# A change to a kernel

A Trainium2 kernel in raw Bass. Each change is traced through the code before it is run; then its result is given, and at the end why.

## The inputs

From the reference program:

~~~python
D_MODEL = 1024
BATCH = 1
SEQ = 256
DEPTH = 2
GRID_W = 64
CTX_LEN = 256
N_EVEN = (DEPTH + 1) // 2
N_ODD = DEPTH // 2
D_FF = 4 * D_MODEL
N_MOD = 6
EPS = 1e-6
F32 = jnp.float32
MLA_HEADS = 8
MLA_NOPE = 64
MLA_ROPE = 32
MLA_V = 64
MLA_QK = MLA_NOPE + MLA_ROPE
MLA_Q_RANK = 3 * D_MODEL // 8
MLA_KV_RANK = D_MODEL // 4
ROPE_THETA = 10000.0
Q_BLOCK = 128
GLA_HEADS = 4
GLA_DK = 64
GLA_DV = 128
GLA_GATE_RANK = 16
GLA_GATE_NORM = 16.0
GLA_CHUNK = 64
GDN_HEADS = 8
GDN_DK = 64
GDN_DV = 128
GDN_CONV = 3
GDN_CHUNK = 64
EVEN_SPLITS = (MLA_Q_RANK, MLA_KV_RANK, MLA_ROPE,
               GLA_HEADS * GLA_DK, GLA_HEADS * GLA_DK, GLA_HEADS * GLA_DV, GLA_HEADS * GLA_DV,
               2 * GLA_GATE_RANK)
EVEN_IN = 2240
MIX_WIDTH = MLA_HEADS * MLA_V + GLA_HEADS * GLA_DV
GDN_QKV = 2 * GDN_HEADS * GDN_DK + GDN_HEADS * GDN_DV
ODD_SPLITS = (GDN_QKV, GDN_HEADS * GDN_DV, 2 * GDN_HEADS, 2 * GDN_HEADS)
ODD_IN = 3104
GDN_WIDTH = GDN_HEADS * GDN_DV
ATT_HEADS = 8
def setup_inputs(seed=0):
    out = dict(first_inputs(seed))
    for name, value in second_inputs(seed + 1).items():
        if name != "x":
            out[name + "_2"] = value
    return out
def setup_inputs(seed=0):
    import zlib
    import numpy as np
    out = dict(_drawn_inputs(seed))
    spreads = {}
    factors = {'mla_q_norm': 8.0,
     'mla_kv_norm': 5.23,
     'gla_gate_bias': 3.865,
     'gla_o_norm': 3.458,
     'gdn_o_norm': 2.942,
     'conv_b_2': 25.657,
     'b_igate_2': 64.0,
     'attn_out_norm_2': 8.026,
     'mlstm_out_norm_2': 14.235}
    for name, (base, spread) in spreads.items():
        noise = np.random.default_rng([zlib.crc32(name.encode()), seed]).standard_normal(out[name].shape)
        drawn = base * np.exp(spread * noise) if base else spread * noise
        out[name] = jnp.asarray(drawn.astype(out[name].dtype))
    for name, factor in factors.items():
        out[name] = (out[name] * factor).astype(out[name].dtype)
    return out
~~~

## The kernel

This version passes the check below. Parts that the changes do not touch are left out, as marked.

~~~python
import math
from contextlib import ExitStack
import numpy as np
import concourse.bass as bass
from concourse import mybir
F32 = mybir.dt.float32
F32R = mybir.dt.float32r
I32 = mybir.dt.int32
U32 = mybir.dt.uint32
ALU = mybir.AluOpType
ACT = mybir.ActivationFunctionType
AX = mybir.AxisListType
ds = bass.ds
P = 128
D = 1024
KD = D // P
TL = 256
TC = 256
TA = TL + TC
EPS = 1e-6
PANEL = 2048
PC = PANEL // KD
# ... lines 23 to 33 left out
D_FF = 4096
# ... lines 35 to 50 left out
    early = [
        ("gla_f", P), ("gla_b", P), ("kpe_swap", P), ("chunk_start", TA),
        ("mla_q", TL), ("mla_qc", 1), ("kr_cos", TL), ("kr_sin", TL), ("gate_up", 4 * P), ("gate_bias", 4),
    ]
    late = [("rot", P), ("lev_f", LEVELS * 64), ("lev_b", LEVELS * 64), ("eye64", 64), ("causal", 2 * TL), ("invf", 1)]
    out, dram, shared = {}, 0, sum(w for _, w in common)
# ... lines 57 to 67 left out
    mlp = [PANEL] * (2 * D_FF // PC)
# ... lines 69 to 91 left out
    rot = np.zeros((P, P))
# ... lines 93 to 131 left out
        at, _, width = SMALL[name]
# ... lines 133 to 224 left out
        self.sem, self.n = sem, 0
    def then(self, eng, ins):
        self.n += 1
        ins.then_inc(self.sem, 1)
        eng.wait_ge(self.sem, self.n)
class Program:
    def __init__(self, nc, ctx, panels, rows, conditions, small, xin, pos, out):
        self.nc, self.ctx = nc, ctx
        self.suffix = ""
        self.panels, self.rows, self.conditions = panels, rows, conditions
# ... lines 235 to 241 left out
        self.xT = self.sb("x_features", [P, KD, TA])
# ... lines 243 to 248 left out
        self.dve_chain = Chain(self.sem("vector_step"))
# ... lines 250 to 255 stand in the diff
        self.split_next = {"act": 0, "dve": 0}
        self.block = None
# ... lines 258 to 260 left out
    def sb(self, name, shape, dt=F32, ctx=None):
        return (ctx or self.ctx).enter_context(self.nc.sbuf_tensor(name + self.suffix, shape, dt))
    def sem(self, name):
        return self.nc.alloc_semaphore(name=name + self.suffix)
    def c(self, name):
        _, at, width = SMALL[name]
        return self.cst[:, at:at + width]
    def take(self, count, sem, per_panel, first=0):
# ... lines 269 to 297 left out
    def split_upto(self, which, eng, m):
        while self.split_next[which] <= m:
            (self.split_act if which == "act" else self.split_dve)(eng, self.split_next[which])
            self.split_next[which] += 1
    def presplit(self, count=2):
        @self.block.scalar
        def _(act):
            self.split_upto("act", act, self.m + count - 1)
        @self.block.vector
        def _(dve):
            self.split_upto("dve", dve, self.m + count - 1)
# ... lines 309 to 321 left out
        def _(sp):
            n = self.streamed
            while n < RAW:
                sp.dma_start(self.raw[:, n, :], self.panels[n, :, :]).then_inc(self.landed[n], 16)
                n += 1
            turns = (total - n) // RAW
            with sp.Fori(0, turns) as q:
                for s in range(n, n + RAW):
                    sp.wait_ge(self.w_split, q * (2 * RAW) + 2 * (s - RAW + 1))
                    sp.dma_start(self.raw[:, s % RAW, :],
                                 self.panels[ds(q * RAW + s, 1), :, :].rearrange("a p n -> p (a n)")
                                 ).then_inc(self.landed[s % RAW], 16)
            for n in range(n + turns * RAW, total):
                sp.wait_ge(self.w_split, 2 * (n - RAW + 1))
                sp.dma_start(self.raw[:, n % RAW, :], self.panels[n, :, :]).then_inc(self.landed[n % RAW], 16)
        self.streamed = total
    def silu(self, name, source, cond, loads=True):
        landed, ready = self.sem(f"{name}_landed"), self.sem(f"{name}_ready")
# ... lines 340 to 344 left out
            def _(act):
                load(act)
# ... lines 347 to 359 left out
        silu, done, out = self.sem(f"{name}_condition_ready"), self.sem(f"{name}_products"), self.sem(f"{name}_ready")
# ... lines 361 to 367 left out
            def _(act):
                for w in ready:
                    act.wait_ge(*w)
                nc.scalar.activation(cols[:].rearrange("p v k -> p (v k)"), self.c("cond"), ACT.Silu).then_inc(silu, 1)
        def finish():
            @self.block.tensor
            def _(pe):
                pe.wait_ge(silu, 1)
                for g in range(FIRST // GROUP):
                    pe.wait_ge(landed[g], 16)
                    for k in range(KD):
                        last = nc.tensor.matmul(self.ps[:, bank, 2 * g:2 * g + 2], buf[:, 2 * g, k * P:(k + 1) * P],
                                                cols[:, 0:2, k], start=(k == 0), stop=(k == KD - 1))
                last.then_inc(done, 1)
        def row_products(dve, groups):
            for g in groups:
                if g == 0:
                    for w in rows_ready:
                        dve.wait_ge(*w)
                dve.wait_ge(landed[g], 16)
                row = buf[:, 2 * g + 1, :]
                for v in range(2):
                    if 2 * g + v:
                        dve.wait_ge(dots, 2 * g + v)
                    nc.vector.scalar_tensor_tensor(
                        row if v else self.scratch[:], row, 1.0, self.cond[v][:], ALU.mult, ALU.mult,
                        accum_out=mod[:, 2 * g + 1, v:v + 1]).then_inc(dots, 1)
# ... lines 395 to 409 left out
        done = self.sem(f"{name}_row_products")
# ... lines 411 to 413 left out
        def _(pool):
            for w in free:
                pool.wait_ge(*w)
            for i, (at, _, _, _, _) in enumerate(rows):
                if i >= nb:
                    pool.wait_ge(done, products[i - nb])
                pool.dma_start(buffers[i % nb], self.rows[at, :, :]).then_inc(landed[i % nb], 16)
# ... lines 421 to 443 left out
    def rstd(self, tmp, name, src, src_ready, groups, n, dim, matrix, bank=0, squares=None,
# ... lines 445 to 452 left out
        sq_ready, summed, root_ready, ready = (
            self.sem(f"{name}_{s}") for s in ("squares_ready", "summed", "root_ready", "rstd_ready"))
        nbanks = (g + per_bank - 1) // per_bank
        sums = self.ps[:, bank:bank + nbanks, :].rearrange("p b n -> p (b n)")[:, 0:g * n]\
            .rearrange("p (g n) -> p g n", n=n)
        @self.block.scalar
        def _(act):
            for b in range(nb):
# ... lines 461 to 466 left out
                nc.scalar.activation(squares[:, b, :], src[:, b, :], ACT.Square).then_inc(sq_ready, 1)
# ... lines 468 to 471 left out
            nc.scalar.activation(root[:], sums, first, bias=self.c("eps"), scale=1.0 / dim).then_inc(root_ready, 1)
# ... lines 473 to 476 left out
        def _(pe):
            for i, blocks in enumerate(groups):
                for b in blocks:
                    pe.wait_ge(sq_ready, b + 1)
                    last = nc.tensor.matmul(sums[:, i, :], matrix, squares[:, b, :],
                                            start=(b == blocks[0]), stop=(b == blocks[-1]))
            last.then_inc(summed, 1)
        @self.block.vector
        def _(dve):
            if meanwhile is not None:
                meanwhile(dve, sq_ready)
            if g == 1:
# ... lines 489 to 494 stand in the diff
        h_ready, ready = self.sem(f"{name}_high_ready"), self.sem(f"{name}_split_ready")
        @self.block.scalar
        def _(act):
            for k in range(nb):
                act.wait_ge(a_ready, k + 1 if counts is None else counts[k])
                nc.scalar.activation(high[:, k, :], a[:, k, :], ACT.Copy).then_inc(h_ready, 1)
        @self.block.vector
        def _(dve):
            for k in range(nb):
                dve.wait_ge(h_ready, k + 1)
                nc.vector.tensor_tensor(low[:, k, :], a[:, k, :], high[:, k, :].bitcast(F32),
                                        ALU.subtract).then_inc(ready, 1)
        return [(ready, nb)]
    def norm_modulate(self, name, weight, mod, nv, shift, scale, n, high, low, ready, bank=0, work=None,
                      scaled_x=None, split_first=2):
        nc = self.nc
        self.presplit(split_first)
        with ExitStack() as tmp:
            x = self.xT[:, :, 0:n]
            gain = self.sb(f"{name}_gain", [P, KD, nv], ctx=tmp)
            scaled, normed, high_ready, split = (self.sem(f"{name}_{s}") for s in (
# ... lines 516 to 535 left out
            def _(dve):
                for w in r_ready:
                    dve.wait_ge(*w)
                for step in range(KD + 1):
                    k = step
                    if k < KD:
                        dve.wait_ge(scaled, k + 1)
                        nc.vector.tensor_tensor(t[:, k, :], t[:, k, :], r[:, 0, :],
                                                ALU.mult).then_inc(normed, 1)
                    k = step - 1
                    if k >= 0:
# ... lines 547 to 551 left out
                        last.then_inc(split, 1)
            @self.block.scalar
            def _(act):
                for k in range(KD):
                    act.wait_ge(normed, k + 1)
                    for v in range(nv):
                        last = nc.scalar.activation(part(high, k, v), part(t, k, v), ACT.Identity,
                                                    bias=mod[:, shift + k, v:v + 1])
                    last.then_inc(high_ready, 1)
        self.presplit(2)
        return [(split, KD)]
    def modulate(self, name, weight, mod, nv, shift, scale, n, high, low, r, r_ready, t, mod_step=None, early=False,
                 meanwhile=None):
        nc, half = self.nc, n // nv
        x = self.xT[:, :, 0:n]
# ... lines 567 to 573 stand in the diff
            def _(dve):
                def gains():
                    if mod_step is not None:
                        mod_step(dve)
                    nc.vector.scalar_tensor_tensor(gain[:], mod[:, scale:scale + KD, 0:nv], 1.0,
                                                   spread(weight, 2, nv), ALU.add, ALU.mult).then_inc(gain_ready, 1)
# ... lines 580 to 586 stand in the diff
                def low_part(k):
                    dve.wait_ge(high_ready, k + 1)
                    nc.vector.tensor_tensor(low[:, k, :], t[:, k, :], high[:, k, :].bitcast(F32),
                                            ALU.subtract).then_inc(split, 1)
                if not early:
# ... lines 592 to 594 left out
                if early:
# ... lines 596 to 598 left out
                    meanwhile(dve)
                    self.split_upto("dve", dve, self.m + 1)
                    dve.wait_ge(normed, KD)
                    gains()
                lag = 1 if early else 2
                for step in range(KD + lag):
# ... lines 605 to 612 stand in the diff
            def _(act):
                if early:
                    self.split_upto("act", act, self.m + 1)
                act.wait_ge(gain_ready, 1)
                for step in range(KD + 1):
# ... lines 618 to 632 stand in the diff
               banks=(0, 1, 2, 3), after=(), beside=None, rising=False, prior=None, info=None, carry=True, first_out=None):
        nc, nb = self.nc, len(banks)
        done = self.sem(f"{name}_products")
        out = {e: self.sem(f"{name}_out_{e}") for e in sorted(set(engines))}
        ms = self.take(panels, done, per_panel)
        self.ends[ms[-1]] = (done, nblocks)
# ... lines 639 to 647 left out
        def _(pe):
            for w in x_ready if not rising else []:
                pe.wait_ge(*w)
            for q in range(nblocks):
# ... lines 652 to 662 left out
                product(q, m, self.ps[:, banks[q % nb], :]).then_inc(done, 1)
# ... lines 664 to 683 left out
        def _(act):
            take_out("act", act)
        @self.block.vector
        def _(dve):
            take_out("dve", dve)
        return [(out[e], sum(w == e for w in who)) for e in out]
    def features(self, high, low, n, nk, offset, order=None):
# ... lines 691 to 722 left out
    def feed_forward(self, name, chunks, gated, n, high, low, a_ready, y, y_free, beside=None):
# ... lines 724 to 728 left out
        sums = self.ps[:, 4:8, :].rearrange("p b (o n) -> p (b o) n", n=n) if keep else None
        up_done, down_done, r_ready, h_ready, hh_ready, hid_ready, y_ready = (
# ... lines 731 to 739 left out
        for kind, c, u in kinds:
            if kind == "up":
                m_of[kind, c, u] = self.take(1, up_done, 1, c * ups + u)[0]
# ... lines 743 to 748 stand in the diff
        hh = self.sb(f"{name}_hidden_h", [P, per, 2, n], F32R, ctx=tmp)
        hl = self.sb(f"{name}_hidden_l", [P, per, 2, n], F32R, ctx=tmp)
        ps = self.ps
        def pe_up(pe, cs, q=None):
            c = cs if q is None else q * per + cs
            for u in range(ups):
# ... lines 755 to 758 left out
                for b in range(2):
                    if cs == 0 and u == 0 and b == 0:
                        self.operand_wait = lambda k: pe.wait_ge(a_ready[0][0], k + 1)
# ... lines 762 to 767 left out
        def open_sums(pe):
            zero, any_rows = self.c("causal")[0:1, TL:TL + P], self.cst[0:1, 0:512]
            for b in (5, 6, 7, 4):
                if b == 4:
                    pe.wait_ge(a_ready[0][0], 1)
                nc.tensor.matmul(ps[:, b, :], zero, any_rows, start=True, stop=False)
        def pe_down_kept(pe, cs, q=None):
# ... lines 775 to 778 left out
            for o in range(KD):
                last = self.product3(sums[:, o, :],
                                     lambda k: self.wh[:, m % 2, k * D + o * P:k * D + (o + 1) * P],
# ... lines 782 to 787 stand in the diff
            m = m_of["down", cs, 0]
            self.wait_split(pe, m, q)
            pe.wait_ge(hid_ready, c + 1)
            for g in range(4):
                if cs > 0 or g >= 2:
                    pe.wait_ge(y_ready, c * 4 + (g - 1))
# ... lines 794 to 798 left out
                last.then_inc(down_done, 1)
        def act_up(act, cs, q=None):
# ... lines 801 to 805 left out
        def act_high(act, cs, q=None):
            c = cs if q is None else q * per + cs
            act.wait_ge(h_ready, c + 1)
            if cs >= per:
                act.wait_ge(down_done, c * signals + signals * (1 - per))
            nc.scalar.activation(hh[:, cs % per], hid[:], ACT.Copy).then_inc(hh_ready, 1)
        def dve_up(dve, cs, q=None):
# ... lines 813 to 822 left out
        def dve_low(dve, cs, q=None):
# ... lines 824 to 827 left out
        def dve_add(dve, cs, q=None, groups=range(4)):
# ... lines 829 to 849 left out
        def step(which, up, high_or_low, add, rows=lambda eng, point: None):
# ... lines 851 to 872 left out
        def _(pe):
            if keep:
                open_sums(pe)
            pe_up(pe, 0)
            def body(pe, cs, q):
                pe_up(pe, cs + 1, q)
                pe_down(pe, cs, q)
            turn(body, pe)
            pe_down(pe, chunks - 1)
        @self.block.scalar
        def _(act):
            self.split_upto("act", act, first + ups)
            act_up(act, 0)
            act_high(act, 0)
            turn(step("act", act_up, act_high, None), act)
            self.split_next["act"] = last_m + 1
        @self.block.vector
        def _(dve):
# ... lines 891 to 898 left out
            else:
                body = step("dve", dve_up, dve_low, add, beside)
                for c in range(chunks - 1):
                    body(dve, c, None)
            if not keep:
                dve_add(dve, chunks - 1)
# ... lines 905 to 919 stand in the diff
                        x, y[:, k, v * half:(v + 1) * half], mod[:, gate + k, v:v + 1], x, ALU.mult, ALU.add)
                last.then_inc(ready, 1)
        return [(ready, KD)]
# ... lines 923 to 927 left out
    high = pr.sb(f"{name}_h", [P, KD, n], F32R, ctx=scope)
    low = pr.sb(f"{name}_l", [P, KD, n], F32R, ctx=scope)
    h_ready, l_ready = pr.sem(f"{name}_high_ready"), pr.sem(f"{name}_split_ready")
    @pr.block.scalar
    def _(act):
        for k in range(KD):
            for w in ready(k) if callable(ready) else ready if k == 0 else []:
                act.wait_ge(*w)
            nc.scalar.activation(high[:, k, :], a[:, k, :], ACT.Copy).then_inc(h_ready, 1)
    @pr.block.vector
    def _(dve):
        for k in range(KD):
            dve.wait_ge(h_ready, k + 1)
            nc.vector.tensor_tensor(low[:, k, :], a[:, k, :], high[:, k, :].bitcast(F32),
                                    ALU.subtract).then_inc(l_ready, 1)
    return high, low, [(l_ready, KD)]
def spread(ap, axis, n):
    shape = list(ap.shape)
    shape.insert(axis, n)
    return ap.unsqueeze(axis).broadcast_to(shape)
def even_mixer(pr, mod, scope, norm_w, x_ready, beside, rest, first_steps, silu_c):
    nc, ps, c, ch = pr.nc, pr.ps, pr.c, pr.dve_chain
    N, H = TA, MLA_HEADS
# ... lines 951 to 965 left out
    high, low = placed("even_h", [P, KD, N], 26, F32R), placed("even_l", [P, KD, N], 34, F32R)
# ... lines 967 to 984 left out
    squares = [y[:, 0:2, :], y[:, 2:4, :]]
    rstd = [y[:, 4:6, :], y[:, 6:8, :]]
# ... lines 987 to 1099 left out
        update = lambda n: ps[:, 6 + n % 2, (n // 2) * P:(n // 2 + 1) * P]
# ... lines 1101 to 1128 left out
    def outputs_out(eng, b):
        eng.wait_ge(o_done, b + 1)
        nc.scalar.activation(gla[:, 2 * b:2 * b + 2, :], pair_banks, ACT.Copy).then_inc(o_out, 1)
        nc.scalar.activation(squares[b], pair_banks, ACT.Square).then_inc(o_squared, 1)
# ... lines 1133 to 1137 left out
            last = nc.tensor.matmul(ps[:, 6 + r, :], c("ones"), squares[b][:, r, :], start=True, stop=True)
        last.then_inc(o_summed, 1)
    def roots(eng, b):
        eng.wait_ge(o_summed, b + 1)
        nc.scalar.activation(rstd[b], pair_banks, ACT.Ln, bias=c("eps"), scale=1.0 / GLA_DV).then_inc(o_log, 1)
        eng.wait_ge(o_log, b + 1)
        nc.scalar.activation(rstd[b], rstd[b], ACT.Exp, scale=-0.5).then_inc(o_r, 1)
# ... lines 1145 to 1152 left out
    in_info, v_info, uq_info, uk_info, uv_info = ({} for _ in range(5))
    begin, finish, row_products, add_bias = first_steps
# ... lines 1155 to 1161 stand in the diff
    tmp.close()
    def log_root(eng, r, bank, dim, summed, log, ready):
# ... lines 1164 to 1188 left out
                last = nc.tensor.matmul(ps[:, 4, :], c("ones"), y[:, k, :], start=(k == 0), stop=(k == 2))
# ... lines 1190 to 1193 left out
                last = nc.tensor.matmul(ps[:, 5, :], c("ones"), y[:, 5 + k, :], start=(k == 0), stop=(k == 1))
# ... lines 1195 to 1285 left out
    def _(pool):
        pool.wait_ge(uv_info["done"], 4)
        for d in range(2):
            nc.gpsimd.memset(flat(att_gla[d]), 0.0).then_inc(zeroed[d], 1)
# ... lines 1290 to 1414 left out
    def _(dve):
# ... lines 1416 to 1419 left out
        def scale(i):
# ... lines 1421 to 1425 left out
            nc.vector.tensor_tensor(att[:, i, :].rearrange("p (h n) -> p h n", n=MV),
                                    ps[:, 4 + i // 2, :].rearrange("p (h n) -> p h n", n=MV),
                                    spread(inv[:, group], 2, MV), ALU.mult).then_inc(a_scaled, 1)
# ... lines 1429 to 1456 left out
        for n, k in enumerate((4, 5, 0, 1, 2, 3, 6, 7)):
            dve.wait_ge(y_high, n + 1)
# ... lines 1459 to 1465 stand in the diff
    y = pr.sb("odd_y", [P, H, TL], ctx=scope)
# ... lines 1467 to 1471 left out
    v_tok = pr.sb("odd_v_tok", [P, 4, 1024], ctx=inner)
    ab = pr.sb("odd_ab", [P, 4, 32], ctx=inner)
    pre_scope = ExitStack()
    pre = pr.sb("odd_conv", [P, 8, N], ctx=pre_scope)
# ... lines 1476 to 1483 stand in the diff
                        beside=lambda which, eng, p: beside(which, eng, 2))
    ab_ready = pr.linear("odd_ab_in", 1, 4, 4, pr.tokens(high, low, 4, 32, KD),
                         pr.copy_out(lambda q: ab[:, q, :]), [], prior=g_info, info=ab_info,
                         beside=lambda which, eng, p: beside(which, eng, 2))
    def conv_out(first):
        def evac(q, which, eng, bank):
            tap = lambda n: c("gdn_conv")[:, n * 16 + first + q:n * 16 + first + q + 1]
            src = bank[:, 0:N].rearrange("p (s t) -> p s t", s=2)
# ... lines 1492 to 1500 left out
    def silu_of(act, info, blocks, signal):
        for q in blocks:
            act.wait_ge(*info["taken"][q])
            nc.scalar.activation(pre[:, q, :], pre[:, q, :], ACT.Silu).then_inc(signal, 1)
# ... lines 1505 to 1528 left out
    pr.linear("odd_v", 4, 2, 8, pr.features(high, low, N, KD, tall_offset), conv_out(8),
              [], engines=("dve",), prior=ab_info, info=v_info, beside=beside_v)
    pr.linear("odd_qk", 4, 2, 8, pr.features(high, low, N, KD, tall_offset), conv_out(0),
              [], engines=("dve",), prior=v_info, info=qk_info, beside=beside_qk, carry=False)
    tmp_a.close()
# ... lines 1534 to 1539 stand in the diff
        r, _, r_ready = pr.rstd(t, "odd_k", pre[:, 4:8, :], [(qk_act, 8)], [[0], [1], [2], [3]], N, 1, c("block64"))
        @pr.block.vector
        def _(dve):
            for w in r_ready:
                dve.wait_ge(*w)
            nc.vector.tensor_tensor(kT[:], pre[:, 4:8, :], r[:], ALU.mult).then_inc(normed, 1)
    with ExitStack() as t:
        r, _, r_ready = pr.rstd(t, "odd_q", pre[:, 0:4, 0:TL], [(normed, 1)], [[0], [1], [2], [3]], TL, 1,
                                c("block64"), bank=4)
        @pr.block.vector
        def _(dve):
            for w in r_ready:
                dve.wait_ge(*w)
            nc.vector.scalar_tensor_tensor(qT[:], pre[:, 0:4, 0:TL], GDN_DK ** -0.5, r[:], ALU.mult, ALU.mult)\
                .then_inc(normed, 1)
    @pr.block.tensor
    def _(pe):
        pe.wait_ge(normed, 2)
        for b in range(4):
            for i in range(4):
                last = nc.tensor.transpose(ps[:, b, i * P:(i + 1) * P], kT[:, b, i * P:(i + 1) * P], c("ident"))
            last.then_inc(k_turned, 1)
    @pr.block.vector
    def _(dve):
        for b in range(4):
            dve.wait_ge(k_turned, b + 1)
            nc.vector.tensor_copy(k_tok[:, :, b * P:(b + 1) * P],
                                  ps[:, b, :].rearrange("p (i n) -> p i n", n=P)).then_inc(kt_ready, 1)
# ... lines 1568 to 1624 left out
    def _(pe):
        pe.wait_ge(la_ready, 1)
        for d, tri in enumerate(("tri_f", "tri_b")):
            nc.tensor.matmul(ps[:, 4, 32 * d:32 * d + 32].rearrange("p (i n) -> p i n", i=4), c(tri),
                             la[:, :, 8 * d:8 * d + 8], start=True, stop=True)
        nc.tensor.matmul(ps[:, 4, 64:128].rearrange("p (i n) -> p i n", i=4), c("ones"), la[:],
                         start=True, stop=True).then_inc(g_done, 1)
# ... lines 1632 to 1647 left out
    S = pr.sb("odd_S", [P, 2, 4, P], ctx=t)
# ... lines 1649 to 2053 left out
    pr.after_rule = (u_done, 2 * STEPS)
    t.close()
    gate_ready, done = pr.sem("odd_gate_ready"), pr.sem("odd_gated")
    with ExitStack() as t:
        @pr.block.scalar
        def _(act):
            nc.scalar.activation(gate[:], gate[:], ACT.Silu).then_inc(gate_ready, 1)
# ... lines 2061 to 2064 left out
        r, _, r_ready = pr.rstd(t, "odd_norm", y[:], [(o_out, lats)], [[h] for h in range(H)],
                                TL, GDN_DV, c("ones"), meanwhile=gated)
        @pr.block.vector
        def _(dve):
            for w in r_ready:
                dve.wait_ge(*w)
            for h in range(H):
                nc.vector.tensor_tensor(y[:, h, :], gate[:, h, :], r[:, h, :], ALU.mult).then_inc(done, 1)
# ... lines 2073 to 2078 left out
    c2 = float(np.float32(np.round((turn - c1) * 2.0 ** 20) / 2.0 ** 20))
# ... lines 2080 to 2082 left out
    angles_ready, ready = pr.sem("angles_ready"), pr.sem("rope_tables_ready")
# ... lines 2084 to 2087 left out
        def _(dve):
            dve.wait_ge(pos_in, 16)
            ch.then(dve, nc.vector.tensor_copy(k[:], pr.pos_sb[:]))
            ch.then(dve, nc.vector.tensor_scalar(ang[:], k[:], c("invf"), None, ALU.mult))
            for dst, quarter in ((sin, 0.0), (cos, 0.25)):
                ch.then(dve, nc.vector.tensor_scalar(k[:], ang[:], 1.0 / turn, quarter, ALU.mult, ALU.add))
                ch.then(dve, nc.vector.tensor_scalar(k[:], k[:], magic, None, ALU.add))
                ch.then(dve, nc.vector.tensor_scalar(k[:], k[:], magic, None, ALU.subtract))
                ch.then(dve, nc.vector.scalar_tensor_tensor(dst[:], k[:], -c1, ang[:], ALU.mult, ALU.add))
                ch.then(dve, nc.vector.scalar_tensor_tensor(dst[:], k[:], -c2, dst[:], ALU.mult, ALU.add))
                ch.then(dve, nc.vector.scalar_tensor_tensor(dst[:], k[:], -c3, dst[:], ALU.mult, ALU.add))
                ch.then(dve, nc.vector.tensor_scalar(dst[:], dst[:], quarter * turn, limit, ALU.add, ALU.min))
                last = nc.vector.tensor_scalar(dst[:], dst[:], -limit, None, ALU.max)
                last.then_inc(angles_ready, 1)
        @pr.block.scalar
        def _(act):
            act.wait_ge(angles_ready, 2)
            nc.scalar.activation(sin[:], sin[:], ACT.Sin).then_inc(ready, 1)
            nc.scalar.activation(cos[:], cos[:], ACT.Sin).then_inc(ready, 1)
    return [(ready, 2)]
def post_add(pr, name, y, y_ready, mod, gate, weight, bank, squares=None, scaled=None):
    nc, ready, normed = pr.nc, pr.sem(f"{name}_added_to_x"), pr.sem(f"{name}_normed")
    scaled = y if scaled is None else scaled
    with ExitStack() as t:
        r, _, r_ready = pr.rstd(t, name, y, y_ready, [list(range(KD))], TL, D, pr.c("ones"), bank, squares)
        gain = pr.sb(f"{name}_gain", [P, KD], ctx=t)
        @pr.block.vector
        def _(dve):
            nc.vector.tensor_tensor(gain[:], mod[:, gate:gate + KD, 0], weight, ALU.mult)
            for w in r_ready:
                dve.wait_ge(*w)
            for step in range(KD + 1):
                if step < KD:
                    nc.vector.tensor_tensor(scaled[:, step, :], y[:, step, :], r[:, 0, :],
                                            ALU.mult).then_inc(normed, 1)
                if step:
                    k, x = step - 1, pr.xT[:, step - 1, 0:TL]
                    dve.wait_ge(normed, step)
                    nc.vector.scalar_tensor_tensor(x, scaled[:, k, :], gain[:, k:k + 1], x, ALU.mult,
                                                   ALU.add).then_inc(ready, 1)
    return [(ready, KD)]
def hybrid_mixer(pr, l, mod, scope, cos, sin, pre_w, tables, qr):
    nc, ps, c, ch = pr.nc, pr.ps, pr.c, pr.dve_chain
    N, H, MH = TL, ATT_HEADS, ML_HEADS
    KI, QM, KA, OM = 2, 3, 11, 15
    high = high_y = pr.sb("mix_h", [P, KD, N], F32R, ctx=scope)
    low = low_y = pr.sb("mix_l", [P, KD, N], F32R, ctx=scope)
# ... lines 2135 to 2139 left out
    rot = pr.sb("mix_rot", [P, 8, N], ctx=inner)
# ... lines 2141 to 2145 left out
    work = pr.sb("index_work", [P, 2, N], ctx=inner)
# ... lines 2147 to 2154 left out
    S = rot[:].rearrange("p (i h) n -> p i h n", i=2)
# ... lines 2156 to 2158 left out
    (cq_squared, cq_summed, cq_rooted, cq_normed, cq_high, cq_split, gates_abs, gates_exp, gates_log, gates_ready,
     idx_rotated, idx_roped, idx_done, idx_relu, mask_ready, row_sums, ml_max, ml_total, weights_ready, em_ready,
     ka_rotated, att_roped, qk_silu, om_sigmoid, ml_products, ml_scored) = (pr.sem(f"mix_{x}") for x in (
         "cq_squared", "cq_summed", "cq_rooted", "cq_normed", "cq_high", "cq_split", "gates_abs", "gates_exp",
# ... lines 2163 to 2169 stand in the diff
        def first(q, bank):
            b = at + q - QM
# ... lines 2172 to 2174 left out
    def block_out(at):
        def evac(q, which, eng, bank):
            dst, src = pj[:, at + q, :], bank[:, 0:N]
# ... lines 2178 to 2195 left out
                last = nc.tensor.matmul(ps[:, 4, 0:N], c("ones"), cq_sq[:, k], start=(k == 0), stop=(k == 1))
# ... lines 2197 to 2242 left out
            nc.tensor.matmul(ps[:, 4, :], c("rot"), flat(qr[:, 4:6, :]), start=True, stop=True)
            nc.tensor.matmul(ps[:, 5, :], c("rot"), flat(qr[:, 6:8, :]), start=True, stop=True)
            nc.tensor.matmul(ps[:, 6, 0:N], c("rot"), pj[:, KI, :], start=True, stop=True).then_inc(idx_rotated, 1)
# ... lines 2246 to 2301 left out
            nc.tensor.matmul(at(1), wide(nlf[:, 0, h:h + 1]), c("ones"), start=False, stop=False)
# ... lines 2303 to 2305 left out
        nc.tensor.matmul(ps[:, 5, 4:8], c("ones"), lf[:, 0], start=False, stop=True).then_inc(row_sums, 1)
# ... lines 2307 to 2362 left out
                last = nc.tensor.matmul(ps[:, 4 + n, :], c("rot"), flat(src), start=True, stop=True)
# ... lines 2364 to 2537 left out
    def _(dve):
# ... lines 2539 to 2591 left out
        for i, bank in enumerate((5, 0)):
            nc.vector.tensor_tensor(att_n[:, i, :].rearrange("p (h n) -> p h n", n=64),
                                    ps[:, bank, :].rearrange("p (h n) -> p h n", n=64),
                                    spread(f_a[:, i], 2, 64), ALU.mult).then_inc(o_scaled, 1)
# ... lines 2596 to 2602 left out
def build(nc, panels, rows, conditions, small, xin, pos, out):
    with ExitStack() as ctx:
        pr = Program(nc, ctx, panels, rows, conditions, small, xin, pos, out)
        const_in, late_in, x_in = (pr.sem(f"{n}_landed") for n in ("constants", "later_constants", "x"))
# ... lines 2607 to 2609 left out
        norm = lambda name, l: pr.c(name)[:, l * KD:(l + 1) * KD]
        def mixer_out(name, y, ready, mod, nv, n, scope, mod_ready=()):
# ... lines 2612 to 2617 left out
        def mlp(l, mod, nv, n, ready, work, rows, bank=4):
            with ExitStack() as t:
                take, outs = work(t)
                beside = lambda eng, point: take(eng, rows.get(point, 0))
                y = pr.sb(f"mlp{l}_y", [P, KD, n], ctx=t)
                high = pr.sb(f"mlp{l}_a_h", [P, KD, n], F32R, ctx=t)
                low = pr.sb(f"mlp{l}_a_l", [P, KD, n], F32R, ctx=t)
# ... lines 2625 to 2639 stand in the diff
            mod = pr.mod1[0]
            load_c, silu_c, silu_ready = pr.silu("c", pr.conditions[:, 0:2, :], pr.cond, loads=False)
            cols_in, rows_in = pr.sem("condition_columns_landed"), pr.sem("last_panel_landed")
            ab = ExitStack()
            load, *first_steps, mod_ready = pr.first_modulation("mod1_0a", [(const_in, 16)], silu_ready, mod, ada_b[0], ab, 7, 16)
            @pr.block.sync
            def _(sp):
                sp.dma_start(pr.cst[:, 0:SMALL_FIRST], small[:, 0:SMALL_FIRST]).then_inc(const_in, 16)
                sp.dma_start(pr.xT[:], xin).then_inc(x_in, 16)
                load_c(sp)
                for g in range(FIRST // GROUP):
                    load(sp, g)
                    if g in (2, 4):
                        m = g // 2 - 1
                        sp.dma_start(pr.raw[:, m, :], pr.panels[m, :, :]).then_inc(pr.landed[m], 16)
                sp.dma_start(pr.raw[:, 2, :], pr.panels[2, :, :]).then_inc(pr.landed[2], 16)
# ... lines 2656 to 2659 left out
            beside = lambda eng, count: take(eng, count)
# ... lines 2661 to 2664 left out
            ready = pr.linear("even_out", 4, 2, 8, pr.features(high, low, TA, KD, tall_offset, [4, 5, 0, 1, 2, 3, 6, 7]),
                              pr.add_gated(mod, 16, 2, TA), y_split, engines=("dve",), banks=(4, 5, 6, 7),
                              after=gates_ready, rising=True,
                              beside=lambda which, eng, p: take_rest(eng, 2) if which == "dve" else None)
            ab.close()
            @pr.block.vector
            def _(dve):
                dve.wait_ge(*rest_ready[0])
# ... lines 2673 to 2678 left out
        def layer1():
            @pr.block.sync
            def _(sp):
                sp.dma_start(pr.cst[:, SMALL_SHARED:SMALL_SHARED + SMALL_W - SMALL_FIRST],
# ... lines 2683 to 2695 stand in the diff
                            (3 * N_MOD, 16, 1, pr.mod2[1], 0, b_mod[1])], slots, [pr.after_rule], []), {1: 1, 2: 1})
            done = pr.sem("final_normed")
            with ExitStack() as t:
                x = pr.xT[:, :, 0:TL]
                r, a, r_ready = pr.rstd(t, "final", x, lambda k: [(ready[0][0], k + 1)], [list(range(KD))], TL, D, pr.c("ones"))
                @pr.block.vector
# ... lines 2702 to 2709 stand in the diff
            mod = pr.mod2[l]
            take = lambda eng, count: None
# ... lines 2712 to 2718 left out
                def _(act):
                    act.dma_start(pr.pos_sb[:], pos).then_inc(pos_in, 16)
                tables = lambda: rope_tables(pr, pos_in, pr.cos, pr.sin)
            with ExitStack() as t:
# ... lines 2723 to 2725 left out
                ready = pr.linear("mix_out", 4, 2, 8,
                                  pr.features(high, low, TL, KD, tall_offset, order),
                                  pr.copy_out(lambda q: out_y[:, q, :]), y_split, rising=True,
                                  beside=lambda which, eng, p: take(eng, 1) if which == "dve" else None)
                (act_out, _), (dve_out, _) = ready
                added = post_add(pr, "mix_post", out_y[:], lambda k: [(act_out if k % 2 else dve_out, k // 2 + 1)],
                                 mod, 16, norm("mix_post", l), 4)
            with ExitStack() as t:
                y = pr.sb("ffn_y", [P, KD, TL], ctx=t)
                high = pr.sb("ffn_a_h", [P, KD, TL], F32R, ctx=t)
                low = pr.sb("ffn_a_l", [P, KD, TL], F32R, ctx=t)
                a_ready = pr.norm_modulate("ffn_pre", norm("ffn_pre", l), mod, 1, 24, 32, TL, high, low,
# ... lines 2738 to 2745 stand in the diff
        for layer in layers:
            with nc.cleanup_on_exit():
# ... lines 2748 to 2774 left out
~~~

## The check

Each version is built for the chip and then run in the instruction-level simulator with its race detector on. The run must end, and the outputs must be finite and agree with the reference within bounds. A version can fail by a data race, a semaphore race, a deadlock, NaN or inf, wrong values, a read of memory that it has not written, or a refusal by the build. The simulator fills memory that was never written with NaN and refuses most reads of bytes that still belong to an earlier tile.

## Change 1, to the kernel above

~~~diff
--- before.py
+++ after.py
@@ -250,6 +250,7 @@
         self.act_chain = Chain(self.sem("scalar_step"))
         self.pool_chain = Chain(self.sem("gpsimd_step"))
         self.slots = self.sb("mod_rows", [P, ROWS, D])
+        self.next_rstd = self.sb("next_rstd", [P, 1, TA])
         self.cond = [self.sb(f"silu_condition_{v}", [P, D]) for v in range(2)]
         self.ends = [None] * len(PLAN)
         self.m = 0
@@ -489,6 +490,11 @@
                 dve.wait_ge(root_ready, 1)
                 nc.vector.reciprocal(r[:], root[:]).then_inc(ready, 1)
         return r, squares, [(ready, 1)]
+    def next_norm(self, scope, name, n, ready, split=False, squares=None):
+        return self.rstd(scope, name, self.xT[:, :, 0:n], ready, [list(range(KD))], n, D, self.c("ones"), 1, squares,
+                         r=self.next_rstd[:, :, 0:n],
+                         between=(lambda act: self.split_upto("act", act, self.m)) if split else None,
+                         meanwhile=(lambda dve, _: self.split_upto("dve", dve, self.m)) if split else None)
     def split_blocks(self, name, a, a_ready, high, low, counts=None):
         nc = self.nc
         nb = a.shape[1]
@@ -567,7 +573,7 @@
         part = lambda buf, k, v: buf[:, k, v * half:(v + 1) * half]
         normed, gain_ready, wide, wide_late, high_ready, split = (self.sem(f"{name}_{s}") for s in (
             "normed", "gain_ready", "modulated", "modulated_late", "high_ready", "split_ready"))
-        shared = early and nv == 2
+        shared = lambda k: nv == 2 and (early or k % 2)
         with ExitStack() as tmp:
             gain = self.sb(f"{name}_gain", [P, KD, nv], ctx=tmp)
             @self.block.vector
@@ -580,7 +586,7 @@
                 def norm(k):
                     nc.vector.tensor_tensor(t[:, k, :], x[:, k, :], r, ALU.mult).then_inc(normed, 1)
                 def late_half(k):
-                    if k == 0:
+                    if k < 2:
                         dve.wait_ge(gain_ready, 1)
                     nc.vector.tensor_scalar(part(t, k, 1), part(t, k, 1), gain[:, k, 1:2],
                                             mod[:, shift + k, 1:2], ALU.mult, ALU.add).then_inc(wide_late, 1)
@@ -605,8 +611,11 @@
                     if step < KD:
                         if not early:
                             norm(step)
-                        elif shared:
+                        elif shared(step):
                             late_half(step)
+                    if not early and 0 < step <= KD and shared(step - 1):
+                        dve.wait_ge(normed, step)
+                        late_half(step - 1)
                     if step >= lag:
                         low_part(step - lag)
             @self.block.scalar
@@ -618,15 +627,15 @@
                     if step < KD:
                         k = step
                         act.wait_ge(normed, k + 1)
-                        for v in range(1 if shared else nv):
+                        for v in range(1 if shared(k) else nv):
                             last = nc.scalar.activation(part(t, k, v), part(t, k, v), ACT.Identity,
                                                         bias=mod[:, shift + k, v:v + 1], scale=gain[:, k, v:v + 1])
                         last.then_inc(wide, 1)
                     if step:
                         k = step - 1
                         act.wait_ge(wide, k + 1)
-                        if shared:
-                            act.wait_ge(wide_late, k + 1)
+                        if shared(k):
+                            act.wait_ge(wide_late, sum(map(bool, map(shared, range(k + 1)))))
                         nc.scalar.activation(high[:, k, :], t[:, k, :], ACT.Copy).then_inc(high_ready, 1)
         return [(split, KD)]
     def linear(self, name, panels, per_panel, nblocks, product, evac, x_ready, engines=("dve", "act"),
@@ -743,6 +752,7 @@
             else:
                 m_of[kind, c, u] = self.take(1, down_done, signals, signals * c)[0]
         last_m = self.m - 1
+        bank_done = self.sem(f"{name}_bank_done")
         tmp = ExitStack()
         act_buf = self.sb(f"{name}_activated", [P, 2, n], ctx=tmp)
         hid = self.sb(f"{name}_hidden", [P, 2, n], ctx=tmp)
@@ -782,6 +792,8 @@
                                      lambda k: self.wl[:, m % 2, k * D + o * P:k * D + (o + 1) * P],
                                      lambda k: hh[:, cs % per, k, :], lambda k: hl[:, cs % per, k, :], 2,
                                      opens=False, closes=(cs == chunks - 1 and o % 2 == 1))
+                if cs == chunks - 1 and o in (1, 3, 5):
+                    last.then_inc(bank_done, 1)
             last.then_inc(down_done, 1)
         def pe_down_added(pe, cs, q=None):
             c = cs if q is None else q * per + cs
@@ -905,15 +917,15 @@
             self.split_next["dve"] = last_m + 1
         tmp.close()
         if keep:
-            return sums, [(down_done, chunks)]
+            return sums, lambda k: [(bank_done, k // 2 + 1) if k < 6 else (down_done, chunks)]
         return y, [(y_ready, 4 * chunks)]
     def add_feed_forward(self, name, y, y_ready, mod, gate, nv, n):
         nc, ready, half = self.nc, self.sem(f"{name}_added_to_x"), n // nv
         @self.block.vector
         def _(dve):
-            for w in y_ready:
-                dve.wait_ge(*w)
             for k in range(KD):
+                for w in y_ready(k) if callable(y_ready) else y_ready if k == 0 else []:
+                    dve.wait_ge(*w)
                 for v in range(nv):
                     x = self.xT[:, k, v * half:(v + 1) * half]
                     last = nc.vector.scalar_tensor_tensor(
@@ -1155,7 +1167,8 @@
     tmp = ExitStack()
     begin()
     r, _, r_ready = pr.rstd(tmp, "norm1_0", pr.xT[:], x_ready, [list(range(KD))], N, D, c("ones"), 0, y,
-                           meanwhile=lambda dve, _: row_products(dve, range(2)), between=silu_c)
+                           meanwhile=lambda dve, _: row_products(dve, range(2)), between=silu_c,
+                           r=pr.next_rstd[:])
     finish()
     a_ready = pr.modulate("norm1_0", norm_w, mod, 2, 0, 8, N, high, low, r[:, 0, :], r_ready, y, mod_step=add_bias,
                           early=True, meanwhile=lambda dve: row_products(dve, range(2, FIRST // GROUP)))
@@ -1459,7 +1472,7 @@
             nc.vector.tensor_tensor(low[:, k, :], gla[:, k - 4, :] if k >= 4 else ps[:, k, :],
                                     high[:, k, :].bitcast(F32), ALU.subtract).then_inc(y_split, 1)
     return high, low, [(y_split, KD)], later
-def odd_mixer(pr, mod, scope, norm_w, ready, beside):
+def odd_mixer(pr, mod, scope, norm_w, late_ready, beside, activate):
     nc, ps, c = pr.nc, pr.ps, pr.c
     N, H = TA, GDN_HEADS
     ch = pr.dve_chain
@@ -1476,8 +1489,10 @@
     tmp_a = ExitStack()
     high = pr.sb("a1_h", [P, KD, N], F32R, ctx=tmp_a)
     low = pr.sb("a1_l", [P, KD, N], F32R, ctx=tmp_a)
-    a_ready = pr.norm_modulate("norm1_1", norm_w, mod, 2, 0, 8, N, high, low, ready, work=pre,
-                               scaled_x=v_tok.rearrange("p i (k n) -> p (i k) n", n=N), split_first=1)
+    a_ready = pr.modulate("norm1_1", norm_w, mod, 2, 0, 8, N, high, low, pr.next_rstd[:, 0, :], [],
+                          v_tok.rearrange("p i (k n) -> p (i k) n", n=N))
+    pr.presplit(2)
+    pr.block.scalar(activate)
     g_info, ab_info, v_info, qk_info = {}, {}, {}, {}
     g_ready = pr.linear("odd_g", 4, 2, 8, pr.features(high, low, TL, KD, tall_offset),
                         pr.copy_out(lambda q: gate[:, q, :]), a_ready, info=g_info, rising=True,
@@ -1534,6 +1549,11 @@
     @pr.block.scalar
     def _(act):
         silu_of(act, qk_info, (6, 7), qk_act)
+    for engine in (pr.block.scalar, pr.block.vector, pr.block.tensor, pr.block.gpsimd):
+        @engine
+        def _(eng):
+            for w in late_ready:
+                eng.wait_ge(*w)
     normed = pr.sem("odd_qk_normed")
     k_turned, kt_ready = pr.sem("odd_k_turned"), pr.sem("odd_k_tokens")
     with ExitStack() as t:
@@ -2163,7 +2183,8 @@
          "gates_log", "gates_ready", "index_rotated", "index_roped", "index_products", "index_relu", "mask_ready",
          "row_sums", "row_max", "row_total", "weights_ready", "floor_ready", "attention_rotated", "attention_roped",
          "qk_silu", "gate_sigmoid", "ml_products", "ml_scored"))
-    a_ready = pr.norm_modulate("mix_pre", pre_w, mod, 1, 0, 8, N, high, low, [], work=rot, scaled_x=qr, split_first=1)
+    a_ready = pr.modulate("mix_pre", pre_w, mod, 1, 0, 8, N, high, low, pr.next_rstd[:, 0, 0:N], [], qr)
+    pr.presplit(2)
     tables_ready = tables()
     tap = lambda b, n: c("conv_w")[:, l * 32 + n * 8 + b:l * 32 + n * 8 + b + 1]
     def conv_first(at):
@@ -2625,15 +2646,20 @@
                 a_ready = pr.norm_modulate(f"norm2_{l}", norm("norm2", l), mod, nv, 24, 32, n, high, low,
                                            lambda k: [(ready[0][0], k + 1)], bank=bank, scaled_x=y)
                 y, y_ready = pr.feed_forward(f"mlp{l}", D_FF // 256, False, n, high, low, a_ready, y, [], beside)
-                return pr.add_feed_forward(f"mlp{l}", y, y_ready + (outs[0] if l == 0 else []), mod, 40, nv, n)
+                if l == 0:
+                    added = pr.add_feed_forward("mlp0", y, y_ready + outs[0], mod, 40, nv, n)
+                    pr.next_norm(t, "norm1_1", n, lambda k: [(added[0][0], k + 1)], split=True)
+                    return added
+                pr.presplit(1)
+                return pr.add_feed_forward("mlp1", y, y_ready, mod, 40, nv, n)
         def store(ready, src):
             stored = pr.sem("out_stored")
             @pr.block.sync
             def _(sp):
-                for w in ready:
-                    sp.wait_ge(*w)
-                sp.dma_start(out, src).then_inc(stored, 16)
-                sp.wait_ge(stored, 16)
+                for k in range(0, KD, 2):
+                    sp.wait_ge(ready[0][0], k + 2)
+                    sp.dma_start(out[:, k:k + 2, :], src[:, k:k + 2, :]).then_inc(stored, 16)
+                sp.wait_ge(stored, 8 * KD)
         pair = ExitStack()
         pr.scratch = pr.sb("mod_scratch", [P, D], ctx=pair)
         def layer0():
@@ -2683,13 +2709,14 @@
                              small[:, SMALL_FIRST:]).then_inc(late_in, 16)
             pr.stream(ends[1])
             mod = pr.mod1[1]
-            _, _, silu_ready = pr.silu("c2", pr.conditions[:, 2:3, :], pr.cond[1:])
+            load, activate, silu_ready = pr.silu("c2", pr.conditions[:, 2:3, :], pr.cond[1:], loads=False)
+            pr.block.scalar(load)
             pr.cond.reverse()
             slots = [pr.slots[:, i, :] for i in range(ROWS)]
             take, _ = pr.row_work("mod2_0a", [(2 * N_MOD, 34, 1, pr.mod2[0], 0, b_mod[0])], slots, [], silu_ready)
             beside = lambda which, eng, count: take(eng, count) if which == "dve" else None
             scope = ExitStack()
-            y, ready = odd_mixer(pr, mod, scope, norm("norm1", 1), [(late_in, 16)], beside)
+            y, ready = odd_mixer(pr, mod, scope, norm("norm1", 1), [(late_in, 16)], beside, activate)
             ready = mixer_out("odd_out", y, ready, mod, 1, TL, scope)
             ready = mlp(1, mod, 1, TL, ready, lambda t: pr.row_work(
                 "mod2_0b", [(2 * N_MOD + 34, 14, 1, pr.mod2[0], 34, b_mod[0]),
@@ -2702,8 +2729,10 @@
                 def _(dve):
                     for w in r_ready:
                         dve.wait_ge(*w)
-                    pr.dve_chain.then(dve, nc.vector.tensor_tensor(x, x, r[:].broadcast_to([P, KD, TL]), ALU.mult))
-                    nc.vector.tensor_tensor(x, x, spread(norm("final", 0), 2, TL), ALU.mult).then_inc(done, 1)
+                    for k in range(KD):
+                        nc.vector.scalar_tensor_tensor(x[:, k, :], x[:, k, :], norm("final", 0)[:, k:k + 1], r[:, 0, :],
+                                                       ALU.mult, ALU.mult).then_inc(done, 1)
+                pr.next_norm(t, "mix_pre_0", TL, lambda k: [(done, k + 1)])
         def second(l):
             pr.suffix = f"_{l}"
             pr.stream(ends[2 + l])
@@ -2738,8 +2767,13 @@
                                            lambda k: [(added[0][0], k + 1)], bank=4, scaled_x=y, split_first=1)
                 sums, sums_ready = pr.feed_forward("ffn", FFN // 256, True, TL, high, low, a_ready, y, [],
                                                    (lambda eng, point: take(eng, 1)) if l == 0 else None)
+                if l == 0:
+                    pr.presplit(1)
+                    squares = pr.sb("next_squares", [P, KD, TL], ctx=t)
                 ready = post_add(pr, "ffn_post", sums, sums_ready, mod, 40, norm("ffn_post", l), 0,
                                  pr.xT[:, :, TL:TA], scaled=y)
+                if l == 0:
+                    pr.next_norm(t, "mix_pre_1", TL, lambda k: [(ready[0][0], k + 1)], squares=squares)
             if l == 1:
                 store(ready, pr.xT[:, :, 0:TL])
         layers = [layer0, layer1, lambda: second(0), lambda: second(1)]
~~~

### Trace

1. Hunks in order.
- `Program`: `next_rstd` [P, 1, 512] fp32, 2 KiB per partition, held for the whole program.
- `next_norm`: calls `rstd` on PSUM bank 1 with output `next_rstd`, optionally splitting panel `self.m`.
- `modulate`: `shared` becomes a function of k; `late_half` runs on odd k in the non-early path; the `wide_late` counts change.
- `feed_forward`: new `bank_done`, and a callable readiness when `keep`.
- `add_feed_forward`: per-k waits.
- `even_mixer`: its `r` lives in `next_rstd`.
- `odd_mixer`: `modulate` replaces `norm_modulate`; `activate` moves later; `late_ready` is waited for after odd_qk.
- `hybrid_mixer`: `modulate` replaces `norm_modulate`.
- `mlp`: `next_norm` for layer 0, `presplit(1)` for layer 1.
- `store`: four DMAs.
- layer1: silu halves separated, final norm per k, `next_norm` for mix_pre_0.
- `second`: `presplit(1)`, `next_squares`, `next_norm` for mix_pre_1.

2. `modulate`, non-early, nv=2. Can DVE and ACT wait on each other? With lag 2, DVE runs steps 0 to 9.
- Step 0: norm(0).
- Step 1: norm(1); shared(0) is 0.
- Step 2: norm(2), waits normed>=2, late_half(1) with its `gain_ready` wait, then low_part(0), needing high_ready 1. ACT reaches that after normed 2 and wide 1, both met.
- Step 3: low_part(1) needs high_ready 2. ACT's step 2 needs normed 3, wide 2 and wide_late = sum(shared 0..1) = 1, given at DVE step 2.
- Middle, k=5: the count is 3 (k=1,3,5), reached at step 6; low_part(5) is at step 7.
- Last, k=7: count 4 at step 8, high_ready 8, low_part(7) at step 9.
No cycle.

3. Do two engines touch the same bytes there? For odd k ACT writes `part(t, k, 0)` and DVE `part(t, k, 1)`, separate columns. ACT's copy to `high` waits for both signals. For even k ACT writes both halves and `wide` stands on the last. `low_part` reads t only after high_ready. The early path with nv=2 has shared true for all k, so its count is k+1 as before; the `not early` guard prevents a second call. With nv=1, shared is false and the ACT loop covers v=0 alone. Closed.

4. `late_half` is a `tensor_scalar` with two fp32 [P, 1] scalars, `gain` and `mod`. The Trainium skill on VectorE asks that two such scalars share a dtype; they do, and everything starts at partition 0. Closed.

5. Who writes `next_rstd` before the norm1_1 read? Layer 0's `next_norm` reciprocal writes [P,1,512]; layer 1 reads `next_rstd[:, 0, :]` with an empty `r_ready`. Layer 1's final scope writes columns 0:256 for second(0), and second(0) writes them for second(1). Ordering rests on the layer boundary, `nc.cleanup_on_exit()` and left-out lines; x itself crosses there too. Names: `rstd` makes squares_ready, summed, root_ready, rstd_ready, which differ from `modulate`'s. The `r=` parameter would be in the left-out continuation of `rstd`'s signature, so it cannot be confirmed.

6. Is bank 1 free for `next_norm`? In layer 0 its first matmul waits for a square made after `added`, hence after `y_ready` and the feed-forward reads. n=512 fp32 fills exactly one bank. In layer 1 "final" uses bank 0 and is finished, since x is rescaled after `r_ready`. Closed.

7. `bank_done`: with n=256, `sums` holds two blocks per bank. o=1,3,5 signal banks 4,5,6; o=7 carries `down_done`. k=0,1 wait for 1, k=2,3 for 2, k=4,5 for 3, k=6,7 for `down_done` = chunks. Can a reader meet PE in a bank? A reader of bank 4 starts when both of its blocks have finished, while PE writes banks 5 to 7. The Trainium skill on TensorE states that matmuls complete in program order, and its PSUM page separates collisions by bank. `closes` is on odd o in the last chunk, the same points. Closed.

8. Does `y_ready` still have the right type? `mlp0` adds a list, `y_ready + outs[0]`, valid when `keep` is false; n=512 would make `sums` eight banks, which ps[:, 4:8] cannot hold. `mlp1` passes it bare, and `add_feed_forward` accepts either. `post_add` hands it to `rstd`, and the mix_post call already passes a callable. Closed.

9. Panels: `split_upto(self.m)` at a layer's end needs the next layer's first panel streamed inside this layer. `stream(ends[...])` has visible loops, but the values of `ends` are left out. If they stopped exactly at the layer, the split would hang. All four places split one panel, and the following `presplit(2)` finds `split_next` already advanced, which is consistent. Open, without a printed contradiction.

10. Late constants: the wait for `late_in` moves after odd_qk. Before it the code uses, among others, norm weights and `gdn_conv`, none in the printed `late` list of rot, lev_f, lev_b, eye64, causal and invf. Scalar, vector, tensor and gpsimd all wait before the level matrices, and mlp1's `causal` use comes later. `activate` precedes odd_g on ACT, and DVE's row work there needs `silu_ready`; `modulate` does not. Closed for the printed lines.

11. Final norm and store: `scalar_tensor_tensor` has scalar [P,1] and two SBUF tensors at partition 0. `done` reaches 8, and ACT waits k+1. In-place x is safe because `r_ready` follows every Square. The four stores wait for 2, 4, 6, 8 and the end waits 64 = 4 × 16. Closed.

12. `next_squares` shifts `post_add`'s buffers. Can its early `gain` write hit memory PE is reading? `gain` is written before the `r_ready` wait. Relative to the released feed-forward scope, with stack placement: `activated` 0–2 KiB, `hidden` 2–4, `hidden_h` from 4, `hidden_l` after it. `next_squares` takes 0–8. If `root` and `r` take 1 KiB each, `gain` stands at 10 KiB.
With per=1 `hidden_l` ends at 8 KiB and nothing is met. With per=2 it covers 8–12, and slot 1 begins at 10 KiB. The last chunk uses slot (chunks-1) % 2. For even chunks that slot could still be read by PE: a race. For odd chunks PE is on slot 0; slot 1 belongs to the previous chunk, which DVE's split of panel m should have waited out, since wl[m % 2] was last used by panel m-2. `per`, `FFN`, the split's waits and `rstd`'s allocations are left out, so this stays possible and unproved.

13. `next_squares` itself: ACT writes it only after `ready`, which follows `r_ready`, the sums and `down_done`, so old hidden readers are finished. Allocating it before `post_add` also keeps its squares off the `r` and `gain` that DVE still reads for later k. Closed.

14. Space: 2 KiB is permanent. Layer 0 adds 16 KiB squares plus a 2 KiB root after the feed-forward's scope is released. The total cannot be formed.

15. Weighing: no printed line produces a certain fault. Ranked possibilities are the `gain` placement in step 12 (race) and then panel coverage in step 9 (hang). The riskiest printed new access, DVE's odd late half of t, is closed by `act.wait_ge(wide_late, sum(...))`. The forecast is a pass, with reserve for the unseen placement.

Verdict before the run: it passes the check (chance of passing: 66 in 100).

### Result

The version passed the check. It also gave the right result on a Trainium2 chip.

## Why change 1 passed

A near version failed with a data race:

~~~text
RaceCondition: Single-core race (core 0)
WRITE(mix_pre_1_squares_0) without proper synchronization with prior op READ(ffn_post_rstd_0) which is DVE instruction #1652, but this WRITE is only synchronized with DVE instructions through #1649.
Prior Instruction I-15466 : DVE TensorTensor out=[dt.float32@ffn_y_0_set+768:[[2048, 128], [1, 256]]] in=[dt.float32@banks_set+2816:[[4096, 128], [1, 256]], dt.float32@ffn_post_rstd_0_set:[[256, 128], [1, 256]]] op=AluOpType.mult  update:S[ffn_post_normed_0]++1
[cut]
~~~

From that version to this one:

~~~diff
--- before.py
+++ after.py
@@ -491,6 +491,6 @@
                 nc.vector.reciprocal(r[:], root[:]).then_inc(ready, 1)
         return r, squares, [(ready, 1)]
-    def next_norm(self, scope, name, n, ready, split=False):
-        return self.rstd(scope, name, self.xT[:, :, 0:n], ready, [list(range(KD))], n, D, self.c("ones"), 1,
+    def next_norm(self, scope, name, n, ready, split=False, squares=None):
+        return self.rstd(scope, name, self.xT[:, :, 0:n], ready, [list(range(KD))], n, D, self.c("ones"), 1, squares,
                          r=self.next_rstd[:, :, 0:n],
                          between=(lambda act: self.split_upto("act", act, self.m)) if split else None,
@@ -2770,8 +2770,9 @@
                 if l == 0:
                     pr.presplit(1)
+                    squares = pr.sb("next_squares", [P, KD, TL], ctx=t)
                 ready = post_add(pr, "ffn_post", sums, sums_ready, mod, 40, norm("ffn_post", l), 0,
                                  pr.xT[:, :, TL:TA], scaled=y)
                 if l == 0:
-                    pr.next_norm(t, "mix_pre_1", TL, lambda k: [(ready[0][0], k + 1)])
+                    pr.next_norm(t, "mix_pre_1", TL, lambda k: [(ready[0][0], k + 1)], squares=squares)
             if l == 1:
                 store(ready, pr.xT[:, :, 0:TL])
~~~

The risky access is the Square writes for `mix_pre_1`. ACT starts them at `ready` 1, while DVE is still in `post_add`'s loop reading `r` for later blocks. `pr.sb("next_squares", [P, KD, TL], ctx=t)` keeps this right: it is allocated in the outer scope before `post_add`, so `post_add`'s own root, `r` and `gain` cannot share its bytes, and `next_norm` hands it to `rstd`.

In the near version `rstd` made its own squares after `post_add`'s scope had closed, and the message shows `mix_pre_1_squares_0` on the bytes of `ffn_post_rstd_0`. The named read writes `ffn_y_0` at element 768 = 3 × 256, so #1652 is the multiply for k=3. DVE's order there is add 0, multiply 2, add 1, multiply 3; counting back, #1649 is the add for k=0, which gives `ready` 1. That is exactly what ACT waited for.

The reused root is likely safe: ACT writes it only after the sum of all eight squares, hence after `ready` 8. The deciding rule comes from the message and the code: where another engine writes reused bytes with no drain or barrier between, it needs a wait covering their last reader. The version passed the simulator and gave the right result on a chip.

The trace in hindsight. The forecast was right. Step 13 decided it: allocation before `post_add` "keeps its squares off the `r` and `gain` that DVE still reads for later k". Step 15 nevertheless ranked the odd late half as the riskiest access.

Step 9 is false in "All four places split one panel": the change adds three, `next_norm(..., split=True)` for layer 0, `presplit(1)` in `mlp` and `presplit(1)` in `second`.

The run settles step 9's panel coverage, step 5's `r=` parameter and step 14's space; the race detector reported nothing for step 12's `gain`. Those steps rested on left-out lines, and step 12's layout on a guess.

To carry over. When a norm is moved to overlap the tail of the previous scoped step and its waits are per block, check whether its new buffers reuse bytes of the closed scope and whether the first wait covers the last reader of those bytes.
